# A change to a kernel

A Trainium2 kernel in raw Bass. Each change is traced through the code before it is run; then its result is given, and at the end why.

## The inputs

From the reference program:

~~~python
D_MODEL = 1024
BATCH = 1
SEQ = 256
DEPTH = 2
N_EVEN = (DEPTH + 1) // 2
N_ODD = DEPTH // 2
POOL_DIM = D_MODEL // 2
POOL_WINDOWS = (2, 4, 8, 16)
N_POOL_GROUPS = len(POOL_WINDOWS)
POOL_GROUP_DIM = POOL_DIM // N_POOL_GROUPS
MLA_HEADS = 8
QK_NOPE_DIM = 64
QK_ROPE_DIM = 32
QK_DIM = QK_NOPE_DIM + QK_ROPE_DIM
V_HEAD_DIM = 64
Q_LORA_RANK = 256
KV_LORA_RANK = 128
ROPE_BASE = 10000.0
Q_BLOCK = 128
EVEN_IN_DIM = POOL_DIM + Q_LORA_RANK + KV_LORA_RANK + QK_ROPE_DIM
EVEN_MIX_DIM = POOL_DIM + MLA_HEADS * V_HEAD_DIM
LRU_WIDTH = D_MODEL
LRU_HEADS = 4
LRU_HEAD_DIM = LRU_WIDTH // LRU_HEADS
CONV_WIDTH = 4
LRU_C = 8.0
MEM_TOKENS = 256
MEM_HEADS = 4
MEM_HEAD_DIM = D_MODEL // MEM_HEADS
D_FF = -(-8 * D_MODEL // (3 * 256)) * 256
RMS_EPS = 1e-6
NEG_INF = -1e30
CHUNK = 64
N_MIXERS = 2
N_HEADS = 16
HEAD_DIM = D_MODEL // N_HEADS
IDX_HEADS = 8
IDX_DIM = 64
TOPK_MAX = 256
ROPE_THETA = 10000.0
SSM_GROUP = 16
N_GROUPS = D_MODEL // SSM_GROUP
SSM_STATE = 64
def setup_inputs(seed=0):
    out = dict(first_inputs(seed))
    for name, value in second_inputs(seed + 1).items():
        if name != "x":
            out[name + "_2"] = value
    return out
def setup_inputs(seed=0):
    import zlib
    import numpy as np
    out = dict(_drawn_inputs(seed))
    spreads = {}
    factors = {'ev_norm': 3.595,
     'ev_pool_scale': 3.606,
     'ev_q_norm': 8.0,
     'ev_kv_norm': 7.825,
     'od_norm': 5.236,
     'od_b_rgate': 8.0,
     'od_b_igate': 8.0,
     'xa_norm_x': 8.0,
     'xa_norm_mem': 8.0,
     'ffn_norm': 2.735,
     'norm_mix_2': 5.742,
     'norm_ffn_2': 6.466,
     'attn_q_gain_2': 8.0,
     'attn_k_gain_2': 8.0,
     'ssm_a_re_2': 64.0,
     'ssm_a_im_2': 37.552,
     'ssm_log_dt_2': 45.096,
     'ssm_b_re_2': 48.36,
     'ssm_b_im_2': 49.944,
     'ssm_c_re_2': 49.672,
     'ssm_c_im_2': 54.312,
     'ffn_conv_b_2': 6.893}
    for name, (base, spread) in spreads.items():
        noise = np.random.default_rng([zlib.crc32(name.encode()), seed]).standard_normal(out[name].shape)
        drawn = base * np.exp(spread * noise) if base else spread * noise
        out[name] = __import__('jax').numpy.asarray(drawn.astype(out[name].dtype))
    for name, factor in factors.items():
        out[name] = (out[name] * factor).astype(out[name].dtype)
    return out
~~~

## The kernel

This version passes the check below. Parts that the changes do not touch are left out, as marked.

~~~python
from contextlib import ExitStack
import concourse.bass as bass
import numpy as np
from concourse import mybir
F32 = mybir.dt.float32
I32 = mybir.dt.int32
ALU = mybir.AluOpType
ACT = mybir.ActivationFunctionType
AX = mybir.AxisListType
P = 128
S = 256
D = 1024
KD = D // P
FF = 2816
KF = FF // P
# ... lines 16 to 18 left out
STATE_TILES = 32
TOPK = 64
RING = 4
SLOT = 1024
# ... lines 23 to 28 left out
TWO_PI = [6.28125, float(np.float32(2 * np.pi - 6.28125) // 2.0**-21 * 2.0**-21)]
TWO_PI.append(2 * np.pi - TWO_PI[0] - TWO_PI[1])
# ... lines 31 to 40 stand in the diff
    ("s5", 0, 32), ("glu", 16, 16),
    ("up3", 44, 44), ("down3", 24, 8),
]
SLOT0, TILE0 = {}, {}
_s = _t = 0
for _name, _n, _m in STAGES:
    SLOT0[_name], TILE0[_name] = _s, _t
# ... lines 48 to 53 stand in the diff
    _n += COUNT[_name][1]
COLS = [
    ("ev_norm", 8), ("pool_scale", 4), ("q_norm", 2), ("kv_norm", 1), ("od_norm", 8), ("conv_w", 32),
    ("conv_b", 8), ("b_r", 8), ("b_i", 8), ("lam", 8), ("xa_x", 16), ("xa_mem", 16), ("ffn_norm", 16),
    ("final_norm", 8), ("c", 8), ("ada_b", 96), ("norm_mix", 16), ("norm_ffn", 16), ("q_gain", 1),
# ... lines 59 to 65 stand in the diff
    COL0[_name] = _n
    _n += _m
NCOLS = _n
# ... lines 69 to 99 left out
        self.eng, self.sem, self.n = eng, sem, 0
# ... lines 101 to 103 left out
        self.eng.wait_ge(self.sem, self.n)
def at(buf, k, n=1, lo=0, hi=P):
# ... lines 106 to 112 stand in the diff
        def sem(name):
            return ctx.enter_context(nc.semaphore(name))
        ring = [sb(f"ring{i}", SLOT) for i in range(RING)]
        cols = sb("cols", NCOLS)
        ones = sb("ones", P)
        X = sb("X", KD * S)
        MEM = sb("MEM", KD * S)
        H = sb("H", KD * S)
        M = sb("M", KD * S)
        SQ = sb("SQ", KD * S)
        Q = sb("Q", KD * S)
        K = sb("K", KD * S)
# ... lines 125 to 144 left out
        small_i = sb("small_i", 32, I32)
        softp = sb("softp", 8)
# ... lines 147 to 157 stand in the diff
        turned = [ctx.enter_context(nc.psum_tensor("turned", [P, 512], F32)), stat]
        loaded = [sem(f"slot_loaded{i}") for i in range(RING)]
        params_in = sem("params_in")
        slot_used = sem("slot_used")
        acc_free = sem("acc_free")
# ... lines 163 to 174 left out
        cond_done = sem("cond_done")
# ... lines 176 to 183 left out
        kr_done = sem("kr_done")
        silu_done = sem("silu_done")
# ... lines 186 to 192 stand in the diff
        lru_max = sem("lru_max")
        lru_out = sem("lru_out")
# ... lines 195 to 219 left out
        def col(name, k=0, n=1, lo=0, hi=P):
            if isinstance(k, int):
                return cols[lo:hi, COL0[name] + k:COL0[name] + k + n]
            return cols[lo:hi, bass.ds(k + COL0[name], n)]
        ident = col("ident", 0, P)
        block = ctx.enter_context(nc.Block())
        @block.sync
        def _(sp):
            sp.dma_start(cols[:], cols_in).then_inc(params_in, 16)
# ... lines 229 to 237 stand in the diff
        @block.tensor
        def _(pe):
# ... lines 240 to 243 left out
            def slot_in(name, j):
                s = SLOT0[name] + j
                pe.wait_ge(loaded[s % RING], 16 * (s // RING + 1))
                return ring[s % RING]
            def bank_free(tile):
                pe.wait_ge(acc_free, tile + 1)
            def product(dst, w, src, cols_per=P, first=True, last=True, fresh=None):
                for n, (k, r) in enumerate(reversed(list(enumerate(src)))):
                    if fresh is not None and n % 2 == 0:
                        pe.wait_ge(norm_out, fresh + n // 2 + 1)
                    mm = nc.tensor.matmul(dst, w[:, k * cols_per:(k + 1) * cols_per], r,
                                          start=first and n == 0, stop=last and n == len(src) - 1)
                return mm
            def linear(name, src, fresh=None):
                n = COUNT[name][0]
                for k in range(n):
# ... lines 260 to 262 left out
                    product(b[:, 0:S], w, [at(src, i) for i in range(KD)], fresh=fresh if k == 0 else None)\
                        .then_inc(slot_used, 1)
            def values(name, src):
                for half in range(2):
                    t = TILE0[name] + 2 * half
                    bank_free(t + 1)
                    for j in range(4):
                        w = slot_in(name, 4 * half + j)
                        for kk in range(2):
                            k = 2 * j + kk
                            for b in range(2):
                                mm = nc.tensor.matmul(acc[(t + b) % 4][:, :], src[:, k * S + b * P:k * S + b * P + P],
                                                      w[:, kk * 512:(kk + 1) * 512], start=k == 0, stop=k == 7)
                        mm.then_inc(slot_used, 1)
            def end_parts(n):
                parts[0] += n
                pe.wait_ge(part_done, parts[0])
                pe.sem_inc(slot_used, 1)
            def norm(src_tiles, whole=True, by_tile=False):
                n, before = norms[0], outs[0]
                norms[0] += 1
                outs[0] += -(-src_tiles // 2)
                if n:
                    pe.wait_ge(norm_vars, n)
                for k in range(src_tiles):
                    if by_tile or k == 0:
                        squares[0] += 1
                        pe.wait_ge(norm_squares, squares[0])
                    mm = nc.tensor.matmul(stat[:, 0:S], ones[:], at(SQ, k), start=k == 0, stop=k == src_tiles - 1)
                mm.then_inc(norm_sums, 1)
                if whole:
                    pe.wait_ge(norm_out, outs[0])
                return before
            def down(name):
                n = COUNT[name][1]
                pe.wait_ge(ffn_mid, 2 + 22 * (int(name[-1]) + 1))
                for k in range(n):
                    bank_free(TILE0[name] + k)
                    b = acc[(TILE0[name] + k) % 4]
                    for c in range(3):
                        w = slot_in(name, 3 * k + c)
# ... lines 304 to 326 stand in the diff
                    h, b = a.units[u]
# ... lines 328 to 332 left out
                    for i, (q, k) in enumerate(zip(qs, ks)):
                        mm = nc.tensor.matmul(score[g % 2][:, 0:a.keys(b)], q, k, start=i == 0, stop=i == len(qs) - 1)
                    mm.then_inc(att_scores, 1)
                def turn(u):
# ... lines 337 to 340 left out
                    for c in range(a.keys(a.units[u][1]) // P):
                        mm = nc.tensor.transpose(turned[g % 2][:, c * P:(c + 1) * P],
                                                 probs[:, (g % 3) * S + c * P:(g % 3) * S + (c + 1) * P], ident)
                    mm.then_inc(att_turned, 1)
                def weigh(u):
# ... lines 346 to 352 left out
                    for i, t in enumerate(a.tiles(h)):
                        lo = 0 if a.tiles_per_head > 1 else DSA_D * (h % 2)
                        for c in range(nk):
                            mm = nc.tensor.matmul(acc[t % 4][lo:lo + width, b * P:(b + 1) * P], v_of(h, c, i),
                                                  probs_t[:, (g % 2) * S + c * P:(g % 2) * S + (c + 1) * P],
                                                  start=c == 0, stop=c == nk - 1)
                    mm.then_inc(att_pv, 1)
# ... lines 360 to 365 left out
                        weigh(s - 2)
# ... lines 367 to 373 stand in the diff
                          lambda h, b: [Q[:, (2 * h + i) * S + b * P:(2 * h + i) * S + b * P + P] for i in range(2)],
                          lambda h, nk: [K[:, (2 * h + i) * S:(2 * h + i) * S + nk] for i in range(2)],
                          lambda h, c, i: V[:, c * D + (2 * h + i) * P:c * D + (2 * h + i + 1) * P])
                pe.wait_ge(acc_free, 4 + TILE0[f"xo{layer}"])
                linear(f"xo{layer}", Y)
            pe.sem_inc(slot_used, RING)
            pe.sem_inc(acc_free, 4)
            pe.wait_ge(params_in, 64)
            pe.wait_ge(ones_set, 1)
            fresh = norm(KD, False)
# ... lines 384 to 395 left out
            for h in range(MLA_H):
                t = TILE0["kv_up"] + h
                bank_free(t)
                product(acc[t % 4][0:NOPE, 0:S], w[:, h * NOPE:(h + 1) * NOPE], [at(H, 2)], NOPE).then_inc(part_done, 1)
# ... lines 400 to 407 left out
            for g in range(4):
                t = TILE0["pool"] + g
                bank_free(t)
                product(acc[t % 4][:, 0:S], w[:, g * P:(g + 1) * P], [at(M, g)]).then_inc(part_done, 1)
# ... lines 412 to 419 left out
            pe.wait_ge(acc_free, 4 + TILE0["ev_out"])
# ... lines 421 to 427 stand in the diff
            linear("od_gate", H)
            for hd in range(4):
                w = slot_in("gates", hd)
                for e in range(4):
                    t = TILE0["gates"] + 4 * hd + e
                    bank_free(t)
                    product(acc[t % 4][:, 0:S], w[:, e * 2 * P:(e + 1) * 2 * P], [at(K, 2 * hd), at(K, 2 * hd + 1)])\
# ... lines 435 to 437 left out
            norm(KD, False)
# ... lines 439 to 446 stand in the diff
            linear("dk", H)
            values("dv", H)
            linear("dqi", H)
            w = slot_in("dki", 0)
            t = TILE0["dki"]
            bank_free(t)
            product(acc[t % 4][:, 0:S], w, [at(H, i) for i in range(KD)]).then_inc(slot_used, 1)
            t = TILE0["dwi"]
            bank_free(t)
            for b in range(2):
                for k in range(KD):
                    mm = nc.tensor.matmul(acc[t % 4][:, b * 8:b * 8 + 8], H[:, k * S + b * P:k * S + (b + 1) * P],
                                          col("w_i", 8 * k, 8), start=k == 0, stop=k == KD - 1)
            mm.then_inc(wi_mm, 1)
# ... lines 461 to 491 left out
            attention(ATT[3],
                      lambda h, b: [Q[DSA_D * (h % 2):DSA_D * (h % 2) + DSA_D,
                                      (h // 2) * S + b * P:(h // 2) * S + b * P + P]],
                      lambda h, nk: [K[DSA_D * (h % 2):DSA_D * (h % 2) + DSA_D, (h // 2) * S:(h // 2) * S + nk]],
# ... lines 496 to 509 stand in the diff
                if c >= 2:
                    pe.wait_ge(s5_bcopy, c - 1)
                for e in range(4):
                    mm = nc.tensor.transpose(score[c % 2][:, e * P:(e + 1) * P],
                                             FFN[:, ((c % 2) * 4 + e) * P:((c % 2) * 4 + e + 1) * P], ident)
                mm.then_inc(s5_bturn, 1)
            pe.wait_ge(s5_bcopy, 2 * STATE_TILES // 4)
            norm(KD, True, True)
            def driven(i):
                for n in range(4):
                    part, e = divmod(n, 2)
                    t = TILE0["s5"] + 4 * i + n
                    bank_free(t)
                    for jj in range(2):
                        st = part * STATE_TILES + 4 * i + 2 * e + jj
                        mm = nc.tensor.matmul(acc[t % 4][:, jj * S:(jj + 1) * S], bT[:, st * P:(st + 1) * P],
                                              at(H, i), start=True, stop=True)
                    mm.then_inc(s5_mm, 1)
            def read_out(i):
# ... lines 529 to 531 left out
                for jj in range(4):
                    for part, name in enumerate(("c_re", "c_im")):
                        mm = nc.tensor.matmul(score[i % 2][32 * jj:32 * jj + 32, 0:S],
                                              col(name, (4 * i + jj) * 32, 32), at(K if part == 0 else V, 4 * (i % 2) + jj),
                                              start=part == 0, stop=part == 1)
                mm.then_inc(s5_y, 1)
# ... lines 538 to 543 left out
            for k in range(16):
                w = slot_in("glu", k)
# ... lines 546 to 552 stand in the diff
        @block.scalar
        def _(act):
# ... lines 555 to 560 left out
            def begin(name):
                act.wait_ge(acc_free, 4 + TILE0[name])
            def norm(src, tiles, first=0, after=None):
                n = norms[0]
                norms[0] += 1
                if n:
                    act.wait_ge(norm_sums, n)
                if after:
                    for k in range(tiles):
                        act.wait_ge(after[0], after[1] + k + 1)
                        nc.scalar.activation(at(SQ, k), at(src, k), ACT.Square).then_inc(norm_squares, 1)
                else:
                    inputs[0] += 1
                    act.wait_ge(norm_in, inputs[0])
                    nc.scalar.activation(SQ[:, 0:tiles * S], at(src, first, tiles), ACT.Square)\
                        .then_inc(norm_squares, 1)
                act.wait_ge(norm_vars, n + 1)
                nc.scalar.activation(root[:], variance[:], ACT.Sqrt).then_inc(norm_rstd, 1)
            def copies(name, dst):
                begin(name)
                n = COUNT[name][1]
                for k in range(n):
                    act.wait_ge(slot_used, RING + SLOT0[name] + 1 + k)
                    nc.scalar.activation(at(dst, k), acc[(TILE0[name] + k) % 4][:, 0:S], ACT.Copy)\
                        .then_inc(acc_free, 1)
            def values(name):
                begin(name)
                for half in range(2):
                    act.wait_ge(slot_used, RING + SLOT0[name] + 4 * half + 4)
# ... lines 590 to 616 left out
            def mem_attention(layer):
                norm(X, KD, after=updated("od_out" if layer else "ev_out"))
                copies(f"xq{layer}", Q)
                copies(f"xk{layer}", K)
                values(f"xv{layer}")
                attention(ATT[1 + layer])
# ... lines 623 to 629 stand in the diff
            def conv_ffn(name, layer):
                begin(name)
                i = layer + 2
                for k in range(22):
                    act.wait_ge(ffn_mid, k + (22 * i + 1))
                    for e in range(2):
                        c = k + (22 if e == 0 else 0)
                        act.wait_ge(slot_used, RING + SLOT0[name] + 1 + k * 2 + e)
                        nc.scalar.activation(at(pair, 2 * (k % 2) + e), acc[(TILE0[name] + 2 * k + e) % 4][:, 0:S],
                                             ACT.Identity, bias=col("fconv_b", c + 44 * layer),
                                             scale=col("fconv_w", c + (3 * layer + 2) * 44)).then_inc(conv_first, 1)
# ... lines 641 to 646 left out
            nc.scalar.activation(cond[:], col("c", 0, 8), ACT.Silu).then_inc(cond_done, 1)
# ... lines 648 to 656 left out
            for g in range(4):
                act.wait_ge(part_done, PARTS0["pool"] + g + 1)
                nc.scalar.activation(at(Y, g), acc[(TILE0["pool"] + g) % 4][:, 0:S], ACT.Copy,
                                     scale=col("pool_scale", g)).then_inc(acc_free, 1)
# ... lines 661 to 667 left out
            for k in range(8):
                act.wait_ge(slot_used, RING + SLOT0["od_xb"] + 1 + k)
                nc.scalar.activation(at(K, k), acc[(TILE0["od_xb"] + k) % 4][:, 0:S], ACT.Identity,
                                     bias=col("conv_b", k), scale=col("conv_w", k + 24)).then_inc(conv_first, 1)
            begin("od_gate")
            for k in range(8):
                act.wait_ge(slot_used, RING + SLOT0["od_gate"] + 1 + k)
                nc.scalar.activation(at(Q, k), acc[(TILE0["od_gate"] + k) % 4][:, 0:S], ACT.Gelu_apprx_tanh)\
                    .then_inc(acc_free, 1)
            for hd in range(4):
                for e in range(4):
# ... lines 679 to 681 left out
                    nc.scalar.activation(at(V if e < 2 else M, k), acc[t % 4][:, 0:S], ACT.Sigmoid,
                                         bias=col("b_r" if e < 2 else "b_i", k)).then_inc(acc_free, 1)
# ... lines 684 to 687 left out
            act.sem_inc(lru_tanh, 1)
# ... lines 689 to 700 left out
            act.wait_ge(slot_used, RING + SLOT0["dki"] + 1)
# ... lines 702 to 706 left out
            for e, (src, dst) in enumerate(((Q, SQ), (K, FFN))):
                nc.scalar.activation(dst[:, 0:KD * S], src[:], ACT.Square).then_inc(head_sq, 1)
            for e, dst in enumerate((SQ, FFN)):
                act.wait_ge(head_var, e + 1)
                nc.scalar.activation(dst[:, 0:KD * S], dst[:, 0:KD * S], ACT.Sqrt).then_inc(head_rstd, 1)
# ... lines 712 to 727 left out
            for c in range(2 * STATE_TILES // 4):
                act.wait_ge(s5_bturn, c + 1)
                nc.scalar.activation(bT[:, c * 512:(c + 1) * 512], score[c % 2][:, :], ACT.Copy).then_inc(s5_bcopy, 1)
# ... lines 731 to 746 left out
            for k in range(8):
                act.wait_ge(slot_used, RING + SLOT0["glu"] + 2 + k * 2)
# ... lines 749 to 754 left out
        def _(pool):
            g = nc.gpsimd
            own = Link(pool, pool_own)
            time = col("time", 0, S)
            turns_hi, turns_lo = small[:, 7 * 32:8 * 32], small[:, 13 * 32:14 * 32]
            pool.wait_ge(s5_turns, 1)
            for i in range(KD):
# ... lines 762 to 771 left out
                for jj in range(4):
                    st = 4 * i + jj
                    ins = g.tensor_scalar(at(T, jj), time, turns_lo[:, st:st + 1], None, ALU.mult)
# ... lines 775 to 777 left out
                pool.sem_inc(s5_angle, 1)
        @block.vector
        def _(dve):
            v = nc.vector
            own = Link(dve, dve_own)
# ... lines 783 to 788 stand in the diff
                n = norms[0]
                norms[0] += 1
                if announce:
                    dve.sem_inc(norm_in, 1)
                dve.wait_ge(norm_sums, n + 1)
                v.tensor_scalar(variance[:], stat[:, 0:S], 1.0 / features, EPS, ALU.mult, ALU.add)\
                    .then_inc(norm_vars, 1)
                dve.wait_ge(norm_rstd, n + 1)
                own(v.reciprocal(rstd[:], root[:]))
                own(v.tensor_tensor(newton[:], rstd[:], rstd[:], ALU.mult))
                own(v.scalar_tensor_tensor(newton[:], newton[:], -0.5, variance[:], ALU.mult, ALU.mult))
                own(v.scalar_tensor_tensor(rstd[:], newton[:], 1.5, rstd[:], ALU.add, ALU.mult))
                for lo in reversed(range(0, tiles, 2)):
                    m = min(2, tiles - lo)
                    rows = rstd[:].unsqueeze(1).broadcast_to([P, m, S])
                    own(v.tensor_tensor(by_tile(at(dst, to + lo, m)), by_tile(at(src, first + lo, m)), rows, ALU.mult))
                    for k in range(lo, lo + m):
                        ins = v.tensor_scalar(at(dst, to + k), at(dst, to + k), gain(k), shift(k) if shift else None,
                                              ALU.mult, *((ALU.add,) if shift else ()))
                    outs[0] += 1
                    ins.then_inc(norm_out, 1)
# ... lines 810 to 816 stand in the diff
                    b = acc[(TILE0[name] + k) % 4][:, 0:S]
                    if gain is None:
                        v.tensor_tensor(at(X, k), b, at(X, k), ALU.add).then_inc(acc_free, 1)
# ... lines 820 to 825 stand in the diff
                own(v.tensor_scalar(tmp, ang, 1 / (2 * np.pi), off, ALU.mult, ALU.add))
                own(v.tensor_scalar(tmp, tmp, ROUND, ROUND, ALU.add, ALU.subtract))
                own(v.scalar_tensor_tensor(dst, tmp, -TWO_PI[0], ang, ALU.mult, ALU.add))
                own(v.scalar_tensor_tensor(dst, tmp, -TWO_PI[1], dst, ALU.mult, ALU.add))
                own(v.scalar_tensor_tensor(dst, tmp, -TWO_PI[2], dst, ALU.mult, ALU.add))
                if quarter:
                    own(v.tensor_scalar(dst, dst, float(np.pi / 2), None, ALU.add))
                own(v.tensor_scalar(dst, dst, 3.1415925, -3.1415925, ALU.min, ALU.max))
            def angle_ready():
                trig[0] += 1
                dve.sem_inc(angles, 1)
            def attention(a, mask):
# ... lines 838 to 841 left out
                for s in range(n + 3):
# ... lines 843 to 867 left out
                    for u, t in out.get(s, []):
                        dve.wait_ge(att_pv, a.unit0 + u + 1)
                        k = t - a.tile0 + (4 if a.n == 0 else 0)
# ... lines 871 to 911 stand in the diff
                return mod[:, bass.ds(k + (48 * layer + part * 8), 1)]
            def mod_norm(layer, e):
                norm(X, KD, lambda k: modgain[:, (2 * layer + e) * 8 + k:(2 * layer + e) * 8 + k + 1], H,
                     shift=lambda k: mod_col(layer, 3 * e, k), announce=layer == e == 0)
            def conv_ffn(layer, before_residual=None):
                name = f"up{layer + 2}"
                begin(name)
                for k in range(22):
                    for e in range(2):
# ... lines 921 to 927 left out
                        own(v.scalar_tensor_tensor(pair[:, z + 2:z + S], b[:, 0:S - 2],
                                                   col("fconv_w", c + 3 * layer * 44),
                                                   pair[:, z + 2:z + S], ALU.mult, ALU.add))
                        dve.sem_inc(acc_free, 1)
                    dve.wait_ge(silu_done, k + (44 + (8 if layer else 0) + 22 * layer + 1))
                    own(v.tensor_tensor(at(FFN, k), at(pair, 2 * (k % 2)), at(pair, 2 * (k % 2) + 1), ALU.mult))
                    dve.sem_inc(ffn_mid, 1)
                if before_residual:
                    before_residual()
                residual(f"down{layer + 2}", 3, lambda k: mod_col(layer, 5, k))
            v.memset(ones[:], 1.0).then_inc(ones_set, 1)
# ... lines 939 to 944 stand in the diff
            for i in range(2):
                own(v.tensor_scalar(at(SQ, 4 + i), at(pos_f, i), col("freq", i), None, ALU.mult))
# ... lines 947 to 950 left out
            own(v.tensor_scalar(at(rope[0], 1), at(rope[0], 1), col("sign"), None, ALU.mult))
            dve.wait_ge(acc_free, 4 + TILE0["ev_in"] + 8)
# ... lines 953 to 967 left out
                own(v.tensor_tensor(newton[:, 0:16], level[0][:, g, pad:pad + 16], col("pool_inv", 16 * g, 16), ALU.mult))
                own(v.tensor_tensor(M[:, g * S:g * S + 16], newton[:, 0:16], Y[:, g * S:g * S + 16], ALU.subtract))
            dve.sem_inc(pooled_done, 1)
# ... lines 971 to 977 left out
            dve.sem_inc(kr_done, 1)
# ... lines 979 to 989 left out
            norm(Y, 1, lambda k: col("kv_norm", k), H, first=6, to=2, features=128)
# ... lines 991 to 995 left out
                v.tensor_copy(V[:, b * D:b * D + 512], acc[(TILE0["kv_up"] + MLA_H + b) % 4][:, :]).then_inc(acc_free, 1)
# ... lines 997 to 1006 stand in the diff
            for k in range(8):
                dve.wait_ge(conv_first, k + 1)
                b = acc[(TILE0["od_xb"] + k) % 4]
                for back in range(1, 4):
                    dst = K[:, bass.ds(k * S + back, S - back)]
# ... lines 1012 to 1017 stand in the diff
            own(v.scalar_tensor_tensor(t[1], lam, -1.0, lam, ALU.mult, ALU.min))
# ... lines 1019 to 1030 left out
            dve.sem_inc(lru_softp, 1)
# ... lines 1032 to 1034 left out
            dve.sem_inc(lru_max, 1)
# ... lines 1036 to 1052 left out
            dve.sem_inc(lru_out, 1)
# ... lines 1054 to 1061 left out
            for e, (buf, dst, gain) in enumerate(((Q, SQ, "q_gain"), (K, FFN, "k_gain"))):
# ... lines 1063 to 1067 left out
                v.reciprocal(dst[:, 0:n8], dst[:, 0:n8]).then_inc(head_var, 1)
# ... lines 1069 to 1073 left out
            for c, (name, lo, n) in enumerate(rope_chunks()):
# ... lines 1075 to 1082 left out
                dve.sem_inc(acc_free, 1)
                dve.sem_inc(rope_done, 1)
            dve.wait_ge(acc_free, 4 + TILE0["att3"])
            for b in range(2):
                nk = P if b == 0 else S
                dst = picked[:, b * S:b * S + nk]
                for h in range(IDX_H):
# ... lines 1090 to 1097 left out
                    dve.sem_inc(idx_used, 1)
# ... lines 1099 to 1111 left out
            def state_parameters():
# ... lines 1113 to 1147 left out
                dve.sem_inc(s5_turns, 1)
# ... lines 1149 to 1158 left out
            for c in range(2 * STATE_TILES // 4):
                if c >= 2:
                    dve.wait_ge(s5_bturn, c - 1)
                part, st0 = divmod(4 * c, STATE_TILES)
# ... lines 1163 to 1167 left out
                dve.sem_inc(s5_block, 1)
# ... lines 1169 to 1175 left out
            for i in range(KD):
# ... lines 1177 to 1181 left out
                for e in range(2):
# ... lines 1183 to 1186 left out
                    dve.sem_inc(acc_free, 1)
                for e in range(2):
# ... lines 1189 to 1192 left out
                    dve.sem_inc(acc_free, 1)
# ... lines 1194 to 1210 left out
                dve.sem_inc(s5_state, 1)
            skip_sum(KD - 1)
            begin("glu")
            for k in range(8):
                dve.wait_ge(silu_done, k + (44 + 22 + 1))
                own(v.tensor_tensor(at(pair, 2 + k % 2), at(pair, k % 2), acc[(TILE0["glu"] + 2 * k) % 4][:, 0:S], ALU.mult))
                dve.sem_inc(acc_free, 2)
# ... lines 1218 to 1241 left out
def _layout_columns(a):
# ... lines 1243 to 1293 left out
    c["tri"] = np.where(np.arange(S)[None, :] <= P + row[:, None], 0.0, NEG)
    qc = row[:, None] // 64
    c["chunk"] = np.concatenate([np.where(row[None, :] // 64 <= qc, 0.0, NEG),
                                 np.where(np.arange(S)[None, :] // 64 <= 2 + qc, 0.0, NEG)], 1)
    inv1 = np.power(10000.0, -np.arange(0, ROPE, 2) / ROPE)
    inv2 = np.power(10000.0, -np.arange(half) / half)
    c["freq"] = np.stack([inv1[row % 16], inv2[row % half]], 1)
    c["sign"] = np.where(row % 32 < 16, -1.0, 1.0)[:, None]
# ... lines 1302 to 1307 stand in the diff
def _tiles(w, order=None):
    k, n = w.shape
    return np.ascontiguousarray(w.reshape(k // P, P, n // P, P).transpose(2, 1, 0, 3)).reshape(n // P, P, k)
def _value_slots(w):
    x = w.reshape(4, 2, P, 2, 512).transpose(3, 0, 2, 1, 4)
    return np.ascontiguousarray(x).reshape(8, P, 1024)
def _down_slots(w):
    x = _tiles(w)
    x = np.concatenate([x, np.zeros((8, P, 3 * SLOT - FF), np.float32)], 2)
# ... lines 1317 to 1322 stand in the diff
    kr = w[:, 896:928]
    swapped = np.concatenate([kr[:, 16:], kr[:, :16]], 1)
    w_in = np.concatenate([w[:, :896], z((D, 64), np.float32), kr, swapped], 1)
    q = a["ev_w_q_up"][0].reshape(256, MLA_H, 96)
    q = np.concatenate([q, q[:, :, 80:96], q[:, :, 64:80]], 2)
    q = q.reshape(2, P, MLA_H, P).transpose(2, 1, 0, 3).reshape(2, 4, P, 2 * P).transpose(0, 2, 1, 3).reshape(2, P, SLOT)
    kv = a["ev_w_kv_up"][0].reshape(P, MLA_H, 128)
    kv = np.concatenate([kv[:, :, :64].reshape(P, 512), kv[:, :, 64:].reshape(P, 512)], 1)[None]
    pool = np.concatenate([a["ev_pool_w"][0].transpose(1, 0, 2).reshape(P, 512), z((P, 512), np.float32)], 1)[None]
    out = [_tiles(w_in), q, kv, pool, _tiles(a["ev_w_out"][0])]
    def mem(i):
        return [_tiles(a["xa_w_q"][i]), _tiles(a["xa_w_kv"][i][:, :D]), _value_slots(a["xa_w_kv"][i][:, D:]),
# ... lines 1335 to 1342 stand in the diff
    out += mem(0) + ffn(0)
    w = a["od_w_in"][0]
    out += [_tiles(w[:, D:]), _tiles(w[:, :D])]
    r, i = (a[n][0].reshape(4, 2, P, 2, P).transpose(0, 2, 3, 1, 4).reshape(4, P, 512)
            for n in ("od_w_rgate", "od_w_igate"))
    out += [np.concatenate([r, i], 2), _tiles(a["od_w_out"][0])]
    out += mem(1) + ffn(1)
    w = a["attn_w_in_2"][0]
    ki = w[:, 3 * D + 512:3 * D + 576]
    out += [_tiles(w[:, :D]), _tiles(w[:, D:2 * D]), _value_slots(w[:, 2 * D:3 * D]), _tiles(w[:, 3 * D:3 * D + 512]),
            _tiles(np.concatenate([ki, ki], 1)), _tiles(a["attn_w_out_2"][0])]
    out += conv(0)
    g = _tiles(a["ssm_w_glu_2"][0])
    out += [_interleave(g[:KD], g[KD:])] + conv(1)
    n = sum(x.shape[0] for x in out)
    assert n == _s, (n, _s)
    return np.concatenate(out + [z((NSLOTS - n, P, SLOT), np.float32)] * (NSLOTS > n))
def _feature_major(x):
    return np.ascontiguousarray(x[0].reshape(S, KD, P).transpose(2, 1, 0)).reshape(P, KD * S)
def kernel(**inputs):
    import concourse.bacc as bacc
    from concourse.bass_utils import run_bass_kernel_spmd
# ... lines 1365 to 1371 stand in the diff
    args = [nc.dram_tensor(n, x.shape, mybir.dt.from_np(x.dtype), kind="ExternalInput").ap() for n, x in arrays.items()]
    out = nc.dram_tensor("y_out", (P, KD * S), F32, kind="ExternalOutput").ap()
    build_program(nc, *args, out)
    r = run_bass_kernel_spmd(nc, [arrays], core_ids=[0])
    y = r.results[0]["y_out"]
    return np.ascontiguousarray(y.reshape(P, KD, S).transpose(2, 1, 0)).reshape(1, S, D)
~~~

## The check

Each version is built for the chip and then run in the instruction-level simulator with its race detector on. The run must end, and the outputs must be finite and agree with the reference within bounds. A version can fail by a data race, a semaphore race, a deadlock, NaN or inf, wrong values, a read of memory that it has not written, or a refusal by the build. The simulator fills memory that was never written with NaN and refuses most reads of bytes that still belong to an earlier tile.

## Change 1, to the kernel above

~~~diff
--- before.py
+++ after.py
@@ -31,10 +31,10 @@
 STAGES = [
     ("ev_in", 8, 8), ("q_up", 2, 8), ("kv_up", 1, 10), ("pool", 1, 4), ("att0", 0, 4), ("ev_out", 8, 8),
     ("xq0", 8, 8), ("xk0", 8, 8), ("xv0", 8, 4), ("att1", 0, 8), ("xo0", 8, 8),
-    ("up0", 88, 44), ("mod0", 4, 0), ("down0", 24, 8),
+    ("up0", 44, 44), ("down0", 24, 8),
     ("od_xb", 8, 8), ("od_gate", 8, 8), ("gates", 4, 16), ("od_out", 8, 8),
-    ("xq1", 8, 8), ("xk1", 8, 8), ("xv1", 8, 4), ("att2", 0, 8), ("xo1", 8, 8),
-    ("up1", 88, 44), ("mod1", 4, 0), ("down1", 24, 8),
+    ("xq1", 8, 8), ("ada_rows0", 0, 1), ("xk1", 8, 8), ("ada_cols0", 0, 1), ("xv1", 8, 4), ("att2", 0, 8), ("xo1", 8, 8),
+    ("up1", 44, 44), ("ada_rows1", 0, 1), ("down1", 24, 8), ("ada_cols1", 0, 1),
     ("dq", 8, 8), ("dk", 8, 8), ("dv", 8, 4), ("dqi", 4, 4), ("dki", 1, 1), ("dwi", 0, 1), ("headsum", 0, 8),
     ("ropes", 0, 11), ("att3", 0, 8), ("do", 8, 8),
     ("up2", 44, 44), ("down2", 24, 8),
@@ -48,6 +48,13 @@
     _s, _t = _s + _n, _t + _m
 NSLOTS = -(-_s // RING) * RING
 COUNT = {name: (n, m) for name, n, m in STAGES}
+ADA_WITH = [("ev_in", 4), ("ev_out", 4), ("xq0", 12), ("xo0", 4), ("up0", 22), ("down0", 8), ("od_gate", 4),
+            ("xq1", 12), ("xo1", 4), ("up1", 22)]
+ADA_SPAN = {"xq0": 24, "xq1": 24}
+ADA_AFTER = [SLOT0[_name] + (i * ADA_SPAN.get(_name, COUNT[_name][0])) // _n
+             for _name, _n in ADA_WITH for i in range(_n)]
+N_ADA = len(ADA_AFTER)
+assert N_ADA == 96 and ADA_AFTER == sorted(ADA_AFTER)
 PARTS0, _n = {}, 0
 for _name in ("q_up", "kv_up", "pool", "gates"):
     PARTS0[_name] = _n
@@ -59,7 +66,7 @@
     ("k_gain", 1), ("d_skip", 8), ("fconv_w", 2 * 3 * 44), ("fconv_b", 88), ("w_i", 64),
     ("a_re", 32), ("a_im", 32), ("log_dt", 32), ("b_re", 512), ("b_im", 512), ("c_re", 1024), ("c_im", 1024),
     ("ident", 128), ("headsum", 128), ("turn", 128), ("tri", 256), ("chunk", 384), ("freq", 2), ("sign", 1),
-    ("pool_inv", 64), ("time", 256),
+    ("pool_inv", 64), ("time", 256), ("pick", 63),
 ]
 COL0, _n = {}, 0
 for _name, _m in COLS:
@@ -106,7 +113,7 @@
     if isinstance(k, int):
         return buf[lo:hi, k * S:(k + n) * S]
     return buf[lo:hi, bass.ds(k * S, n * S)]
-def build_program(nc, stream, cols_in, x_in, mem_in, pos_in, out):
+def build_program(nc, stream, ada_in, cols_in, x_in, mem_in, pos_in, out):
     with ExitStack() as ctx:
         def sb(name, width, dt=F32):
             return ctx.enter_context(nc.sbuf_tensor(name, [P, width], dt))
@@ -147,11 +154,13 @@
         cond = sb("cond", 8)
         mod = sb("mod", 2 * 48)
         modgain = sb("modgain", 4 * 8)
-        weighted = sb("weighted", 4 * P)
+        ada_rows = sb("ada_rows", P)
         wi = sb("wi", 2 * IDX_H)
         picked = sb("picked", 2 * S)
         top8 = sb("top8", 8)
         bT = sb("bT", 2 * STATE_TILES * P)
+        ada_ring = [bT[:, i * SLOT:(i + 1) * SLOT] for i in range(2)]
+        ada_acc = bT[:, 2 * SLOT:8 * SLOT]
         acc = [ctx.enter_context(nc.psum_tensor(f"acc{i}", [P, 512], F32)) for i in range(4)]
         score = [ctx.enter_context(nc.psum_tensor(f"score{i}", [P, 512], F32)) for i in range(2)]
         stat = ctx.enter_context(nc.psum_tensor("stat", [P, 512], F32))
@@ -186,7 +195,11 @@
         conv_first = sem("conv_first")
         ffn_mid = sem("ffn_mid")
         mod_done = sem("mod_done")
-        ada_sums = sem("ada_sums")
+        ada_loaded = [sem(f"ada_loaded{i}") for i in range(2)]
+        ada_used = sem("ada_used")
+        ada_summed = sem("ada_summed")
+        ada_turn = sem("ada_turn")
+        ada_rows_out = sem("ada_rows_out")
         lru_softp = sem("lru_softp")
         lru_tanh = sem("lru_tanh")
         lru_root = sem("lru_root")
@@ -229,9 +242,15 @@
             sp.dma_start(X[:], x_in).then_inc(params_in, 16)
             sp.dma_start(MEM[:], mem_in).then_inc(params_in, 16)
             sp.dma_start(pos_i[:], pos_in).then_inc(params_in, 16)
+            ada = 0
             for s in range(NSLOTS):
                 sp.wait_ge(slot_used, s + 1)
                 sp.dma_start(ring[s % RING][:], stream[s]).then_inc(loaded[s % RING], 16)
+                while ada < N_ADA and ADA_AFTER[ada] == s:
+                    if ada >= 2:
+                        sp.wait_ge(ada_used, ada - 1)
+                    sp.dma_start(ada_ring[ada % 2], ada_in[ada]).then_inc(ada_loaded[ada % 2], 16)
+                    ada += 1
             sp.wait_ge(acc_free, 4 + TILE0["down3"] + 8)
             sp.dma_start(out, X[:]).then_inc(stored, 16)
             sp.wait_ge(stored, 16)
@@ -304,23 +323,27 @@
                         lo, hi = 8 * c, min(8 * c + 8, KF)
                         product(b[:, 0:S], w, [at(FFN, i) for i in range(lo, hi)], first=c == 0, last=c == 2)\
                             .then_inc(slot_used, 1)
-            def modulation(sums, count, dst):
-                pe.wait_ge(ada_sums, count)
-                nc.tensor.matmul(dst, sums, ones[:, 0:1], start=True, stop=True).then_inc(slot_used, 1)
-            def up_with_modulation(name, layer, fresh):
-                for k in range(22):
-                    for e in range(2):
-                        w = slot_in(name, 4 * k + e)
-                        bank_free(TILE0[name] + 2 * k + e)
-                        b = acc[(TILE0[name] + 2 * k + e) % 4]
-                        product(b[:, 0:S], w, [at(H, i) for i in range(KD)],
-                                fresh=fresh if k == e == 0 else None).then_inc(slot_used, 1)
-                    for e in range(2):
-                        n = (2 * k + e) % 4
-                        modulation(weighted[:, n * P:(n + 1) * P], k * 2 + (48 * layer + e + 1),
-                                   b[:, S + e:S + e + 1])
-                for e in range(4):
-                    modulation(weighted[:, e * P:(e + 1) * P], 48 * layer + 45 + e, stat[:, e:e + 1])
+            def ada_rows_of(layer):
+                pe.wait_ge(ada_summed, layer + 1)
+                t = TILE0[f"ada_rows{layer}"]
+                bank_free(t)
+                for r in range(12):
+                    for e in range(4):
+                        n = 12 * e + r
+                        mm = nc.tensor.matmul(acc[t % 4][32 * e:32 * e + 32, 0:P], col("pick", 31 - r, 32),
+                                              ada_acc[:, n * P:(n + 1) * P], start=r == 0, stop=r == 11)
+                mm.then_inc(ada_turn, 1)
+            def ada_cols_of(layer):
+                pe.wait_ge(ada_rows_out, layer + 1)
+                t = TILE0[f"ada_cols{layer}"]
+                bank_free(t)
+                nc.tensor.transpose(acc[t % 4][:, 0:P], ada_rows[:], ident).then_inc(ada_turn, 1)
+            def up(name, fresh):
+                for k in range(44):
+                    w = slot_in(name, k)
+                    bank_free(TILE0[name] + k)
+                    product(acc[(TILE0[name] + k) % 4][:, 0:S], w, [at(H, i) for i in range(KD)],
+                            fresh=fresh if k == 0 else None).then_inc(slot_used, 1)
             def attention(a, q_of, k_of, v_of):
                 n = len(a.units)
                 def scores(u):
@@ -367,7 +390,11 @@
             def mem_attention(layer):
                 fresh = norm(KD, False, True)
                 linear(f"xq{layer}", H, fresh)
+                if layer == 1:
+                    ada_rows_of(0)
                 linear(f"xk{layer}", M)
+                if layer == 1:
+                    ada_cols_of(0)
                 values(f"xv{layer}", M)
                 pe.wait_ge(acc_free, 4 + TILE0[f"att{layer + 1}"])
                 attention(ATT[1 + layer],
@@ -421,7 +448,7 @@
             linear("ev_out", Y)
             mem_attention(0)
             fresh = norm(KD, False, True)
-            up_with_modulation("up0", 0, fresh)
+            up("up0", fresh)
             down("down0")
             fresh = norm(KD, False, True)
             linear("od_xb", H, fresh)
@@ -439,8 +466,10 @@
             linear("od_out", Y)
             mem_attention(1)
             fresh = norm(KD, False, True)
-            up_with_modulation("up1", 1, fresh)
+            up("up1", fresh)
+            ada_rows_of(1)
             down("down1")
+            ada_cols_of(1)
             norm(KD, True, True)
             fresh = norm(KD, False)
             linear("dq", H, fresh)
@@ -496,14 +525,7 @@
                       lambda h, c, i: V[:, c * D + h * DSA_D:c * D + (h + 1) * DSA_D])
             pe.wait_ge(acc_free, 4 + TILE0["do"])
             linear("do", Y)
-            def conv_up(name, fresh):
-                for k in range(44):
-                    w = slot_in(name, k)
-                    bank_free(TILE0[name] + k)
-                    b = acc[(TILE0[name] + k) % 4]
-                    product(b[:, 0:S], w, [at(H, i) for i in range(KD)], fresh=fresh if k == 0 else None)\
-                        .then_inc(slot_used, 1)
-            conv_up("up2", norm(KD, False, True))
+            up("up2", norm(KD, False, True))
             down("down2")
             for c in range(2 * STATE_TILES // 4):
                 pe.wait_ge(s5_block, c + 1)
@@ -546,7 +568,7 @@
                 bank_free(TILE0["glu"] + k)
                 b = acc[(TILE0["glu"] + k) % 4]
                 product(b[:, 0:S], w, [at(Y, i) for i in range(KD)]).then_inc(slot_used, 1)
-            conv_up("up3", norm(KD, False, True))
+            up("up3", norm(KD, False, True))
             down("down3")
             for s in range(_s, NSLOTS):
                 pe.wait_ge(loaded[s % RING], 16 * (s // RING + 1))
@@ -623,7 +645,7 @@
             def swiglu(name, i):
                 begin(name)
                 for k in range(22):
-                    act.wait_ge(slot_used, RING + SLOT0[name] + 1 + k * 4)
+                    act.wait_ge(slot_used, RING + SLOT0[name] + 1 + k * 2)
                     act.wait_ge(ffn_mid, k + (22 * i + 1))
                     nc.scalar.activation(at(pair, k % 2), acc[(TILE0[name] + 2 * k) % 4][:, 0:S], ACT.Silu)\
                         .then_inc(silu_done, 1)
@@ -783,6 +805,7 @@
             norms = [0]
             outs = [0]
             trig = [0]
+            adas = [0]
             def begin(name):
                 dve.wait_ge(acc_free, 4 + TILE0[name])
             def norm(src, tiles, gain, dst, first=0, to=0, shift=None, features=D, announce=True):
@@ -810,7 +833,7 @@
                 dve.wait_ge(norm_out, outs[0])
             def by_tile(ap):
                 return ap.rearrange("p (k t) -> p k t", t=S)
-            def residual(name, slots_per_tile=1, gain=None):
+            def residual(name, slots_per_tile=1, gain=None, ada_per=0):
                 begin(name)
                 for k in range(8):
                     dve.wait_ge(slot_used, RING + SLOT0[name] + slots_per_tile + k * slots_per_tile)
@@ -820,6 +843,8 @@
                     else:
                         v.scalar_tensor_tensor(at(X, k), b, gain(k), at(X, k), ALU.mult, ALU.add)\
                             .then_inc(acc_free, 1)
+                    if ada_per and k % (8 // ada_per) == 0:
+                        ada(1)
                 dve.wait_ge(acc_free, 4 + TILE0[name] + 8)
             def wrapped(dst, ang, tmp, quarter):
                 off = 0.25 if quarter else 0.0
@@ -871,41 +896,65 @@
                         v.tensor_copy(at(Y, k), acc[t % 4][:, 0:S]).then_inc(acc_free, 1)
             def mem_attention(layer):
                 norm(X, KD, lambda k: col("xa_x", 8 * layer + k), H, announce=False)
+                ada(6)
+                if layer == 1:
+                    ada_rows_of(0)
+                ada(3)
+                if layer == 1:
+                    ada_cols_of(0)
+                ada(3)
                 begin(f"att{layer + 1}")
                 attention(ATT[1 + layer], None)
-                residual(f"xo{layer}")
-            def weigh_ada(name, j, n):
-                s = SLOT0[name] + j
-                dve.wait_ge(loaded[s % RING], 16 * (s // RING + 1))
-                w = ring[s % RING][:].rearrange("p (k n) -> p k n", n=P)
-                own(v.tensor_tensor(w, w, cond[:].unsqueeze(2).broadcast_to([P, KD, P]), ALU.mult))
-                own(v.tensor_reduce(weighted[:, n * P:(n + 1) * P], w.rearrange("p k n -> p n k"), AX.X, ALU.add))
-                dve.sem_inc(ada_sums, 1)
+                residual(f"xo{layer}", ada_per=4)
+            def ada(n):
+                for a in range(adas[0], adas[0] + n):
+                    layer, cb, k = a // 48, a // 8 % 6, a % 8
+                    dve.wait_ge(ada_loaded[a % 2], 16 * (a // 2 + 1))
+                    if a == 48:
+                        dve.wait_ge(ada_turn, 1)
+                    sums = ada_acc[:, cb * SLOT:(cb + 1) * SLOT]
+                    if k == 0:
+                        own(v.tensor_scalar(sums, ada_ring[a % 2], cond[:, k:k + 1], None, ALU.mult))
+                    else:
+                        own(v.scalar_tensor_tensor(sums, ada_ring[a % 2], cond[:, k:k + 1], sums, ALU.mult, ALU.add))
+                    dve.sem_inc(ada_used, 1)
+                    if a % 48 == 47:
+                        dve.sem_inc(ada_summed, 1)
+                adas[0] += n
+            def ada_rows_of(layer):
+                begin(f"ada_rows{layer}")
+                t = TILE0[f"ada_rows{layer}"]
+                dve.wait_ge(ada_turn, 2 * layer + 1)
+                own(v.tensor_copy(ada_rows[:], acc[t % 4][:, 0:P]))
+                dve.sem_inc(acc_free, 1)
+                dve.sem_inc(ada_rows_out, 1)
+            def ada_cols_of(layer):
+                begin(f"ada_cols{layer}")
+                t = TILE0[f"ada_cols{layer}"]
+                dve.wait_ge(ada_turn, 2 * layer + 2)
+                own(v.tensor_tensor(mod[:, 48 * layer:48 * layer + 48].rearrange("p (e r) -> p e r", r=12),
+                                    acc[t % 4][:, 0:P].rearrange("p (e r) -> p e r", r=32)[:, :, 0:12],
+                                    col("ada_b", 48 * layer, 48).rearrange("p (e r) -> p e r", r=12), ALU.add))
+                dve.sem_inc(acc_free, 1)
+                for e, (gain, part) in enumerate((("norm_mix", 1), ("norm_ffn", 4))):
+                    own(v.scalar_tensor_tensor(modgain[:, (2 * layer + e) * 8:(2 * layer + e) * 8 + 8],
+                                               mod[:, 48 * layer + part * 8:48 * layer + part * 8 + 8], 1.0,
+                                               col(gain, 8 * layer, 8), ALU.add, ALU.mult))
             def swiglu(name, layer):
                 begin(name)
                 for k in range(22):
-                    for e in range(2):
-                        weigh_ada(name, 4 * k + 2 + e, (2 * k + e) % 4)
-                    dve.wait_ge(slot_used, RING + SLOT0[name] + 4 + k * 4)
+                    ada(1)
+                    dve.wait_ge(slot_used, RING + SLOT0[name] + 2 + k * 2)
                     dve.wait_ge(silu_done, k + (22 * layer + 1))
-                    v.tensor_copy(mod[:, bass.ds(k * 2 + 48 * layer, 2)],
-                                  acc[(TILE0[name] + 2 * k + 1) % 4][:, S:S + 2])
                     v.tensor_tensor(at(FFN, k), at(pair, k % 2), acc[(TILE0[name] + 2 * k + 1) % 4][:, 0:S],
                                     ALU.mult).then_inc(acc_free, 2)
                     dve.wait_ge(acc_free, k * 2 + (4 + TILE0[name] + 2))
                     dve.sem_inc(ffn_mid, 1)
-                for e in range(4):
-                    weigh_ada(f"mod{layer}", e, e)
-                dve.wait_ge(slot_used, RING + SLOT0[f"mod{layer}"] + 4)
-                own(v.tensor_copy(mod[:, 48 * layer + 44:48 * layer + 48], stat[:, 0:4]))
-                own(v.tensor_tensor(mod[:, 48 * layer:48 * layer + 48], mod[:, 48 * layer:48 * layer + 48],
-                                    col("ada_b", 48 * layer, 48), ALU.add))
-                for e, (gain, part) in enumerate((("norm_mix", 1), ("norm_ffn", 4))):
-                    own(v.scalar_tensor_tensor(modgain[:, (2 * layer + e) * 8:(2 * layer + e) * 8 + 8],
-                                               mod[:, 48 * layer + part * 8:48 * layer + part * 8 + 8], 1.0,
-                                               col(gain, 8 * layer, 8), ALU.add, ALU.mult))
-                dve.sem_inc(mod_done, 1)
-                residual(f"down{layer}", 3)
+                if layer == 1:
+                    ada_rows_of(1)
+                residual(f"down{layer}", 3, ada_per=8 if layer == 0 else 0)
+                if layer == 1:
+                    ada_cols_of(1)
             def mod_col(layer, part, k):
                 if isinstance(k, int):
                     return mod[:, 48 * layer + part * 8 + k:48 * layer + part * 8 + k + 1]
@@ -939,6 +988,8 @@
             dve.sem_inc(ffn_mid, 2)
             dve.wait_ge(params_in, 64)
             norm(X, KD, lambda k: col("ev_norm", k), H)
+            dve.wait_ge(cond_done, 1)
+            ada(4)
             own(v.tensor_copy(pos_f[:], pos_i[:]))
             own(v.tensor_scalar(keep[:], at(pos_f, 0), 0.0, None, ALU.not_equal))
             own(v.tensor_scalar(restart[:], at(pos_f, 0), 0.0, None, ALU.is_equal))
@@ -997,10 +1048,9 @@
             begin("att0")
             attention(ATT[0], lambda b: col("tri", P, P) if b == 0 else col("tri", 0, S))
             norm(MEM, KD, lambda k: col("xa_mem", k), M)
-            residual("ev_out")
+            residual("ev_out", ada_per=4)
             mem_attention(0)
             norm(X, KD, lambda k: col("ffn_norm", k), H, announce=False)
-            dve.wait_ge(cond_done, 1)
             swiglu("up0", 0)
             norm(X, KD, lambda k: col("od_norm", k), H, announce=False)
             begin("od_xb")
@@ -1012,6 +1062,7 @@
                     own(v.scalar_tensor_tensor(dst, b[:, 0:S - back], col("conv_w", k + 8 * (3 - back)), dst,
                                                ALU.mult, ALU.add))
                 dve.sem_inc(acc_free, 1)
+            ada(4)
             lam = col("lam", 0, 8)
             t = [small[:, 32 * i:32 * i + 8] for i in range(10)]
             own(v.tensor_scalar(t[0], lam, -1.0, 0.0, ALU.mult, ALU.max))
@@ -1302,6 +1353,7 @@
     t = np.arange(16)
     c["pool_inv"] = np.tile(np.concatenate([1.0 / np.minimum(t + 1, 2 << g) for g in range(4)])[None], (P, 1))
     c["time"] = np.tile(np.arange(S)[None], (P, 1))
+    c["pick"] = np.tile((np.arange(63) == 31)[None], (P, 1))
     for name, n in COLS:
         assert c[name].shape == (P, n), (name, c[name].shape)
     return np.concatenate([np.asarray(c[name], np.float32) for name, _ in COLS], 1)
@@ -1317,6 +1369,9 @@
     return x.reshape(8, P, 3, SLOT).transpose(0, 2, 1, 3).reshape(24, P, SLOT)
 def _interleave(*parts):
     return np.stack(parts, 1).reshape(-1, P, SLOT)
+def _layout_ada(a):
+    x = a["ada_w_2"].reshape(2, KD, P, 6, SLOT).transpose(0, 3, 1, 2, 4)
+    return np.ascontiguousarray(x).reshape(96, P, SLOT)
 def _layout_stream(a):
     z = np.zeros
     w = a["ev_w_in"][0]
@@ -1335,8 +1390,7 @@
                 _tiles(a["xa_w_o"][i])]
     def ffn(i):
         gu = _tiles(a["ffn_w_gate_up"][i])
-        ada = _tiles(a["ada_w_2"][i])
-        return [_interleave(gu[:KF], gu[KF:], ada[0:44:2], ada[1:44:2]), ada[44:], _down_slots(a["ffn_w_down"][i])]
+        return [_interleave(gu[:KF], gu[KF:]), _down_slots(a["ffn_w_down"][i])]
     def conv(i):
         u = _tiles(a["ffn_w_up_2"][i])
         return [_interleave(u[KF:], u[:KF]), _down_slots(a["ffn_w_down_2"][i])]
@@ -1365,7 +1419,7 @@
     a = {k: np.asarray(v) for k, v in inputs.items()}
     positions = np.concatenate([np.tile(a[n].reshape(1, S), (P, 1)) for n in ("positions", "positions_2")], 1)
     arrays = {
-        "stream": _layout_stream(a), "cols_in": _layout_columns(a), "x_in": _feature_major(a["x"]),
+        "stream": _layout_stream(a), "ada_in": _layout_ada(a), "cols_in": _layout_columns(a), "x_in": _feature_major(a["x"]),
         "mem_in": _feature_major(a["mem"]), "pos_in": np.ascontiguousarray(positions.astype(np.int32)),
     }
     nc = bacc.Bacc("TRN2", target_bir_lowering=False, num_devices=1)
~~~

### Trace

1. Hunks in order.
- STAGES: `up0`/`up1` go from 88 to 44 slots; `mod0`/`mod1` go; `ada_rows*`/`ada_cols*` are added with 0 slots and 1 tile each.
- ADA_WITH, ADA_SPAN and ADA_AFTER schedule 96 extra loads.
- COLS gains `pick`, 63 wide.
- `build_program` takes `ada_in`.
- SBUF: `weighted` (512 columns) becomes `ada_rows` (128); `ada_ring` and `ada_acc` are views of `bT`.
- Semaphores: `ada_sums` goes; `ada_loaded[2]`, `ada_used`, `ada_summed`, `ada_turn`, `ada_rows_out` arrive.
- Sync queue: ada DMAs are interleaved with the ring loads.
- PE: `modulation` and `up_with_modulation` become `ada_rows_of`, `ada_cols_of` and `up`; `conv_up` becomes `up`.
- ACT: the swiglu stride on `slot_used` goes from 4 to 2.
- DVE: counter `adas`, `residual(..., ada_per)`, `ada`, `ada_rows_of`, `ada_cols_of`, a new `swiglu`; `mod_done` is no longer incremented there; calls `ada(4)` appear after the first norm and after `od_xb`.
- Host: `pick`, `_layout_ada`, and the stream without ada.

2. Does the schedule assert hold? Counts: 4+4+12+4+22+8+4+12+4+22 = 96. Within `xq0` the offsets are i*24//12 = 0, 2, …, 22, and `xo0` starts at `xq0`+24. `up0` gives 0, 2, …, 42 of 44, and `down0` gives 0, 3, …, 21 of 24. The list is sorted, so the assert passes.

3. Space. `bT` is 2*32*128 = 8192 columns, eight SLOTs. The ring takes columns 0 to 2047 and `ada_acc` 2048 to 8191, which is 6 × 1024 and matches `cb` 0..5. `weighted` to `ada_rows` frees 384 columns against 63 added, so the footprint shrinks.

4. Ring reuse on the sync queue. Load a goes to buffer a%2 after `sp.wait_ge(ada_used, ada - 1)`, meaning a-2 was consumed. DVE waits `ada_loaded[a % 2]` for 16*(a//2+1). For a=2: `ada_used` >= 1, load value 32. The buffer holds one DMA in flight, because a-2 was waited for before being consumed, so the semaphore count is sound. `own(...)` waits for the DVE operation before `dve.sem_inc(ada_used, 1)`. No race is found here.

5. Can the sync queue stall early, before DVE gets to its adas? `ev_in` loads a=0..3 at slots 0, 2, 4, 6; a=2 needs `ada_used` 1. DVE reaches `ada(4)` after the first norm, which needs `params_in` and the ACT/PE norm exchange, then `cond_done`, an increment on the ACT queue. The ACT lines around it are left out. In `ev_out`, a=4 and a=5 are consumed at residual k=0 and k=2; a=6, at slot +4, needs `ada_used` 5, satisfied after k=0. Load a=7 at slot +6 needs 6, satisfied after k=2. Progress continues.

6. `mem_attention(0)`: DVE takes a=8..19. Load a=13 follows slot `xq0`+10, and the xq and xk tiles are evacuated by ACT `copies`, not DVE. Load a=19 follows `xv0`+6, whose earlier slots PE consumes with ACT evacuation. No cycle. In `xo0`, `k % 2 == 0` gives a=20..23 at k=0, 2, 4, 6.

7. `up0`: DVE does `ada(1)` and then waits `slot_used` >= RING+SLOT0+2+2k. First trip k=0: a=24, two slots used. Middle k=10: a=34, 22 slots. Last k=21: a=45, 44 slots. ACT waits for +1+2k, the even tile. PE uses banks TILE0+2k and +2k+1; `acc_free` rises by 2 after DVE's multiply, which itself waited for `silu_done`. The counts agree with COUNT = 44.

8. Next the accumulator. Layer 0 covers a=0..47 and fills all six slots. Layer 1 begins at a=48 with k=0 and cb=0, overwriting `ada_acc` slot 0. Who protects layer 0's sums? `if a == 48: dve.wait_ge(ada_turn, 1)`. Only `ada_rows_of` and `ada_cols_of` on PE increment `ada_turn`, a semaphore new in this change.

9. Where does DVE meet a=48? Running total: `ada(4)` → 4; `residual("ev_out", ada_per=4)` → 8; `mem_attention(0)` 6+3+3 → 20; `xo0` → 24; `up0` → 46; then `residual(f"down{layer}", 3, ada_per=8 if layer == 0 else 0)`. With `8 // 8` = 1 every k calls `ada(1)`: k=0 is a=46, k=1 is a=47 (`ada_summed` becomes 1), k=2 is a=48. So DVE stops at down0, k=2, until `ada_turn` >= 1.

10. Where is PE's first `ada_turn` increment? `if layer == 1: ada_rows_of(0)` sits in `mem_attention(1)`, after `linear("xq1", ...)`. Before it PE must pass `down("down0")`, then `norm(KD, False, True)`, `od_xb`, `od_gate`, gates and `od_out`. Could PE run ahead? `down("down0")` k=7 needs `bank_free` = `acc_free` >= TILE0+8. The base of 4 plus three residual tiles freed (k=0, 1, 2; the k=2 add is issued before its ada) gives TILE0+7. PE therefore sticks at tile 7 of down0. Even past that, the following norm needs X squares after all residual tiles.

11. Can another agent free it? ACT in `down0` frees no banks: `residual` on DVE does. The sync queue only loads. The cycle is DVE on `ada_turn`, PE on `acc_free`, DVE the only one to free. It does not depend on timing.

12. Step 9's position checked against the load side: a=48 follows slot down0+6 and waits `ada_used` >= 47, satisfied once a=46 is done. The load arrives, so the stop is the `ada_turn` wait and not the DMA.

13. Remaining places, briefly.
- `ada_rows_of`: outputs start at partitions 0, 32, 64, 96, with `start` at r=0 in each. The Trainium skill's PSUM page says bits clear per bank × quadrant, so the four interleaved groups do not clear each other.
- `pick` columns 31-r..62-r put the one at row r. After the transpose, column 32e+r is row r of group e, i.e. block 12e+r, matching the `mod` layout.
- `mod_done` loses its increment; any waiter would be in omitted lines, and none is printed.

14. Weighing. Allocation, operands and the earlier races close through step 7. The first certain failure is step 9: DVE waits in down0 for a PE instruction placed after `xq1`, while PE needs DVE for down0's last bank. The forecast is a deadlock, on every schedule.

Verdict before the run: it deadlocks (chance of passing: 3 in 100).

### Result

The version deadlocked.

~~~text
DeadlockException: Deadlock detected!
simulate(): machine quiescent with 60 timeline(s) still parked — deadlock:
  core 0 I-2531: parked on SemWait { wait: SyncWait { sync_type: semaphore, id: 101, ant_name: Some("slot_loaded1"), wait_mode: sem_ge_imm, wait_value: Some(448), wait_reg: None }, receive_overhead_ns: 29 }
  core 0 I-373: parked on SemWait { wait: SyncWait { sync_type: semaphore, id: 135, ant_name: Some("ada_used"), wait_mode: sem_ge_imm, wait_value: Some(49), wait_reg: None }, receive_overhead_ns: 0 }
  core 0 I-7030: parked on SemWait { wait: SyncWait { sync_type: semaphore, id: 106, ant_name: Some("acc_free"), wait_mode: sem_ge_imm, wait_value: Some(130), wait_reg: None }, receive_overhead_ns: 8 }
[cut]
~~~

## Trying a fix

Steps 8, 9 and 11 found it: DVE waits at a=48. Sync's `ada_used` 49 is load 50, count 48; likely PE's `slot_loaded1` 448 is slot 109, before step 10's tile 7. The message is cut. Rows 0 must precede load 48; between `up0` and `down0` mirrors layer 1.

~~~diff
--- before.py
+++ after.py
@@ -32,7 +32,7 @@
     ("ev_in", 8, 8), ("q_up", 2, 8), ("kv_up", 1, 10), ("pool", 1, 4), ("att0", 0, 4), ("ev_out", 8, 8),
     ("xq0", 8, 8), ("xk0", 8, 8), ("xv0", 8, 4), ("att1", 0, 8), ("xo0", 8, 8),
-    ("up0", 44, 44), ("down0", 24, 8),
+    ("up0", 44, 44), ("ada_rows0", 0, 1), ("down0", 24, 8),
     ("od_xb", 8, 8), ("od_gate", 8, 8), ("gates", 4, 16), ("od_out", 8, 8),
-    ("xq1", 8, 8), ("ada_rows0", 0, 1), ("xk1", 8, 8), ("ada_cols0", 0, 1), ("xv1", 8, 4), ("att2", 0, 8), ("xo1", 8, 8),
+    ("xq1", 8, 8), ("xk1", 8, 8), ("ada_cols0", 0, 1), ("xv1", 8, 4), ("att2", 0, 8), ("xo1", 8, 8),
     ("up1", 44, 44), ("ada_rows1", 0, 1), ("down1", 24, 8), ("ada_cols1", 0, 1),
     ("dq", 8, 8), ("dk", 8, 8), ("dv", 8, 4), ("dqi", 4, 4), ("dki", 1, 1), ("dwi", 0, 1), ("headsum", 0, 8),
@@ -49,5 +49,5 @@
 NSLOTS = -(-_s // RING) * RING
 COUNT = {name: (n, m) for name, n, m in STAGES}
-ADA_WITH = [("ev_in", 4), ("ev_out", 4), ("xq0", 12), ("xo0", 4), ("up0", 22), ("down0", 8), ("od_gate", 4),
+ADA_WITH = [("ev_in", 6), ("ev_out", 4), ("xq0", 12), ("xo0", 4), ("up0", 22), ("down0", 8), ("od_gate", 2),
             ("xq1", 12), ("xo1", 4), ("up1", 22)]
 ADA_SPAN = {"xq0": 24, "xq1": 24}
@@ -391,6 +391,4 @@
                 fresh = norm(KD, False, True)
                 linear(f"xq{layer}", H, fresh)
-                if layer == 1:
-                    ada_rows_of(0)
                 linear(f"xk{layer}", M)
                 if layer == 1:
@@ -450,4 +448,5 @@
             fresh = norm(KD, False, True)
             up("up0", fresh)
+            ada_rows_of(0)
             down("down0")
             fresh = norm(KD, False, True)
@@ -898,6 +897,4 @@
                 norm(X, KD, lambda k: col("xa_x", 8 * layer + k), H, announce=False)
                 ada(6)
-                if layer == 1:
-                    ada_rows_of(0)
                 ada(3)
                 if layer == 1:
@@ -951,6 +948,5 @@
                     dve.wait_ge(acc_free, k * 2 + (4 + TILE0[name] + 2))
                     dve.sem_inc(ffn_mid, 1)
-                if layer == 1:
-                    ada_rows_of(1)
+                ada_rows_of(layer)
                 residual(f"down{layer}", 3, ada_per=8 if layer == 0 else 0)
                 if layer == 1:
@@ -990,5 +986,5 @@
             norm(X, KD, lambda k: col("ev_norm", k), H)
             dve.wait_ge(cond_done, 1)
-            ada(4)
+            ada(6)
             own(v.tensor_copy(pos_f[:], pos_i[:]))
             own(v.tensor_scalar(keep[:], at(pos_f, 0), 0.0, None, ALU.not_equal))
@@ -1063,5 +1059,5 @@
                                                ALU.mult, ALU.add))
                 dve.sem_inc(acc_free, 1)
-            ada(4)
+            ada(2)
             lam = col("lam", 0, 8)
             t = [small[:, 32 * i:32 * i + 8] for i in range(10)]
~~~

DVE's totals become 6, 10, 22, 26, 48 at the end of `up0`, so PE can reduce layer 0 before DVE takes a=48 in `down0`; the schedule still totals 96. Tiles from `down0` through `xq1` move by one bank, which the printed code follows through TILE0. A left-out wait on `mod_done`, or a left-out line that fixes a bank, remains the main risk. The rows and columns products also run for the first time. A pass is likelier than not. Chance of passing: 77 in 100.

The patched version passed the check.

The run confirms that the deadlock is gone and that the moved row products give right values; it was not run on a chip. The patch cures the fault. With it, `down0`'s residual starts after the copy of layer 0's rows. "Rows 0 must precede load 48" is too strict: the load fills `ada_ring`, and only DVE's write at a=48 must follow. The guessed risk in `mod_done` did not show.

## Why change 1 failed

The rule comes from the code: a wait needs an increment whose own path does not depend on work placed behind that wait. In the kernel before the change, DVE reused a quarter of `weighted` only after it had waited on `slot_used` for the PE product that read it. That product followed in the same trip of `up0`, so no wait reached into a later stage. A chip would hang too; the Trainium skill's page on debugging hangs lists unsatisfiable semaphore waits as a cause.

The trace in hindsight. Step 9 decided it: DVE stops at `down0`, k=2, a=48.

Step 10 is false in "PE therefore sticks at tile 7 of down0": PE stops earlier, at the second chunk of tile 4, for a ring slot that was never loaded. Step 11 is therefore false in "PE on acc_free", and its "The sync queue only loads" leaves out that this queue is itself parked, on `ada_used` before a=50. Step 14 repeats the error in "PE needs DVE for down0's last bank": PE never reaches that bank. The root, DVE on `ada_turn`, stands regardless, and step 10's remark on the following norm leads to it.

The load for a=48 did arrive, as step 12 says. Step 5 (the scalar engine's lines around `cond_done`) and step 13 (`mod_done`) touched left-out lines; the verdict did not rest on them, and the patched version passed with both as they were.

To carry over. When a reused accumulator is guarded by a wait on another engine's semaphore, count the call at which the wait is met and check that the other engine's increment is issued before anything that needs work placed after that wait. Include the load queue that paces both engines in the count.
